# A change to a kernel

A Trainium2 kernel in raw Bass. Each change is traced through the code before it is run; then its result is given, and at the end why.

## The inputs

From the reference program:

~~~python
D_MODEL = 1024
BATCH = 1
SEQ = 256
DEPTH = 1
DEC_BATCH = 8
DEC_SEQ = 1
PAST_LEN = 256
PAGE_SIZE = 128
HEAD_DIM = 64
NSA_HEADS = 8
NSA_KV_HEADS = 2
NSA_GROUP = NSA_HEADS // NSA_KV_HEADS
CMP_BLOCK = 32
CMP_STRIDE = 16
CMP_HIDDEN = 256
SEL_BLOCK = 64
N_SEL = 8
WINDOW = 512
NSA_Q_BLOCK = 64
MOBA_HEADS = 8
MOBA_BLOCK = 256
MOBA_TOPK = 3
MOBA_Q_BLOCK = 32
N_EXPERTS = 32
TOP_K = 4
D_FF = D_MODEL
SWIGLU_LIMIT = 7.0
SWIGLU_ALPHA = 1.702
MOE_BLOCK = 128
ROPE_THETA = 10000.0
EPS = 1e-6
NEG = -1e30
POS_BIG = 1e30
kernel_name = 'nsa_moba_gated_hybrid_moe_step'
~~~

The reference program's inputs, by name, type and shape:

~~~text
x_prompt: float32 [1, 256, 1024]
x_sample: float32 [8, 1, 1024]
cache_nsa_cmp_k: float32 [20, 128, 2, 64]
cache_nsa_cmp_v: float32 [20, 128, 2, 64]
cache_nsa_sel_k: float32 [20, 128, 2, 64]
cache_nsa_sel_v: float32 [20, 128, 2, 64]
cache_nsa_win_k: float32 [8, 256, 2, 64]
cache_nsa_win_v: float32 [8, 256, 2, 64]
cache_moba_k: float32 [20, 128, 8, 64]
cache_moba_v: float32 [20, 128, 8, 64]
page_table: int32 [8, 2]
norm_attn: float32 [1024]
w_in: float32 [1024, 4888]
g_qa: float32 [64]
g_ka: float32 [3, 64]
g_kc: float32 [64]
cmp_pos_k: float32 [32, 64]
cmp_w1_k: float32 [2048, 256]
cmp_w2_k: float32 [256, 64]
cmp_pos_v: float32 [32, 64]
cmp_w1_v: float32 [2048, 256]
cmp_w2_v: float32 [256, 64]
g_qb: float32 [64]
g_kb: float32 [64]
w_up_a: float32 [512, 1024]
w_up_b: float32 [512, 1024]
w_out: float32 [1024, 1024]
norm_ffn: float32 [1024]
w_router: float32 [1024, 32]
b_router: float32 [32]
w_gu: float32 [32, 1024, 2048]
b_gu: float32 [32, 2048]
w_down: float32 [32, 1024, 1024]
b_down: float32 [32, 1024]
~~~

## The kernel

This version passes the check below. Parts that the changes do not touch are left out, as marked.

~~~python
from contextlib import ExitStack
import numpy as np
import concourse.bass as bass
from concourse import mybir
F32 = mybir.dt.float32
I32 = mybir.dt.int32
BF16 = mybir.dt.bfloat16
U32 = mybir.dt.uint32
ALU = mybir.AluOpType
ACT = mybir.ActivationFunctionType
X = mybir.AxisListType.X
P = 128
# ... lines 13 to 45 left out
def constants():
# ... lines 47 to 49 left out
    pos = np.zeros((P, NT))
# ... lines 51 to 57 left out
    parts["causal"] = np.concatenate([np.zeros((P, P)), np.where(p[None, :] > p[:, None], BIG, 0.0)], 1)
# ... lines 59 to 71 left out
    rz = np.zeros((P, 4, P))
# ... lines 73 to 100 left out
def build(nc, t, const_at, const_w):
    ctx = ExitStack()
    with ctx:
        total = 57040
        arena = ctx.enter_context(nc.sbuf_tensor("arena", [P, total], F32))
        banks = ctx.enter_context(nc.psum_tensor("banks", [P, 8, 512], F32))
# ... lines 107 to 178 left out
        def load_item(eng, n):
# ... lines 180 to 184 left out
            elif isinstance(item, tuple):
                _, names, pair = item
# ... lines 187 to 225 left out
        x_in, gain_in, n_root, n_scaled, n_turned = [sem(f"n_x{i}") for i in range(NT)], sem("n_gain"), sem("n_root"), sem("n_scaled"), sem("n_turned")
# ... lines 227 to 388 left out
        def rows_of(piece, e):
            kind, _, part = piece
# ... lines 391 to 606 left out
        def attend_pe(pe):
# ... lines 608 to 628 left out
            for part, rows, _ in pieces:
# ... lines 630 to 657 left out
            def turn_probs(u):
# ... lines 659 to 661 left out
                for x in range(2):
# ... lines 663 to 665 left out
                    for i, _, n, c in blocks_of(units[u]):
# ... lines 667 to 670 left out
            def unit_values(u):
# ... lines 672 to 680 left out
                if kind == "moba":
                    for i, _, n, _ in blocks_of(units[u]):
# ... lines 683 to 791 left out
        def attend_act(act):
# ... lines 793 to 807 left out
            for u in range(UNITS + 1):
                done = 0
                if u < UNITS:
                    for x in range(2):
                        for k, (i, _, n, c) in enumerate(blocks_of(units[u])):
# ... lines 813 to 896 left out
        def attend_dve(dve):
            copy_keys(dve, nc.vector.tensor_copy, (1,))
            dve.wait_ge(n_clear, CLEARED + 3)
            for i, dst in enumerate((kc_rows, vc_rows)):
                dve.wait_ge(packed_done, i + 1)
                for part, rows, _ in pieces:
# ... lines 903 to 961 left out
            def unit_min(u):
# ... lines 963 to 965 left out
                for x in range(2):
                    for k, (i, _, n, c) in enumerate(blocks_of(units[u])):
                        nc.vector.tensor_tensor_reduce(prob[u % 2][x][:, c:c + n], banks[:, 2 * (u % 2) + x, c:c + n], causal[:, 2 * P - n:2 * P],
                                                       1.0, 3e38, ALU.add, ALU.min, mins[u % 2][:, 2 * x + k:2 * x + k + 1]).then_inc(a_min, 1)
            def unit_scale(u):
# ... lines 971 to 977 left out
                for x in range(2):
                    for k, (i, _, n, c) in enumerate(blocks_of(units[u])):
# ... lines 980 to 1081 left out
        S = {n: sem("e_" + n) for n in names}
# ... lines 1083 to 1367 left out
        def keep_warm(n, bank):
            for _ in range(n):
# ... lines 1370 to 1581 left out
                    nc.tensor.matmul(banks[:, 7, 0:1], const("before"), over[:, 1:2], start=True, stop=True).then_inc(l_found, 1)
                if c == 3:
                    pe.wait_ge(l_wanted, 2)
                    nc.tensor.matmul(banks[:, 7, 1:2], const("before"), over[:, 3:4], start=True, stop=True)
# ... lines 1586 to 1914 left out
                        e = listed_expert(dve, k)
                        for i in range(NT):
                            last = nc.vector.tensor_scalar(past[:, i:i + 1], rank[:, i, bass.ds(e, 1)], over_base[:, bass.ds(k, 1)], None, ALU.subtract)
                        last.then_inc(o_past, 1)
                        dve.wait_ge(o_past, k + 1)
                        select(lambda i: past[:, i:i + 1])
                        picked(const("expert_of")[0:SPLIT, bass.ds(e, 1)], 0)
                        gain_rowsT(dve, m)
                        clip_product(dve, m)
                        product(dve, m)
                        select_by_slot(dve, k + PAIRS + 1, over_slot[:, bass.ds(k, 1)], k + 1)
                        dve.wait_ge(stored["y"], y_store_count)
                        dve.wait_ge(t_added, 6 * k + 6)
                        add_tokens(dve, 5 * k + 5)
        def cached(eng, b):
            for g in range(N_PAGES):
                page = eng.value_load(pages[0:1, 2 * b + g:2 * b + g + 1], min_val=0, max_val=t["cache_nsa_cmp_k"].shape[0] - 1)
                for kv, name in enumerate(("cache_nsa_cmp_k", "cache_nsa_cmp_v")):
                    for group in range(NSA_G):
                        eng.dma_start(cmp_rows[kv][64 * g:64 * g + 64, 1 + b, group].rearrange("p (two d) -> p two d", two=2),
                                      t[name][page].rearrange("(p two) g d -> p g two d", two=2)[:, group]).then_inc(cache_in, 16)
        with nc.Block() as block:
            @block.sync
            def _(sp):
                first, source = items[0](0)
                sp.dma_start(x[:, 0, :], t["x_prompt"][0, 0:P, :]).then_inc(x_in[0], 16)
                sp.dma_start(cst[:, 0:P], t["const"][:, 0:P]).then_inc(ident_in, 16)
                sp.dma_start(gain_rows, t["norm_attn"].rearrange("(c p) -> c p", p=P)).then_inc(gain_in, 16)
                sp.dma_start(first[:, 0:2, :], source[:, 0:2, :]).then_inc(half_in, 16)
                sp.dma_start(x[:, 1, :], t["x_prompt"][0, P:2 * P, :]).then_inc(x_in[1], 16)
                sp.dma_start(first[:, 2:4, :], source[:, 2:4, :]).then_inc(quarter_in, 16)
                sp.dma_start(first[:, 4:KC, :], source[:, 4:KC, :]).then_inc(ring_in[0], 16)
                sp.dma_start(x[0:DB, 2, :], t["x_sample"].rearrange("a b d -> (a b) d")).then_inc(x_in[2], 16)
                load_item(sp, 1)
                for i, v in enumerate([t["g_qa"], t["g_ka"][0], t["g_ka"][1], t["g_ka"][2], t["g_qb"], t["g_kb"], t["g_kc"]]):
                    sp.dma_start(head_gain[:, i, :], v.partition_broadcast(P)).then_inc(vec_in, 16)
                sp.dma_start(cst[:, P:const_w], t["const"][:, P:const_w]).then_inc(const_in, 16)
                sp.dma_start(pages[0:1, :], t["page_table"].rearrange("a b -> (a b)").unsqueeze(0)).then_inc(pages_in, 16)
                small_weights(sp)
                for n in range(2, RING):
                    load_item(sp, n)
                sp.wait_ge(pages_in, 16)
                def keep_kv(n):
                    sp.wait_ge(rope_done, n + 1)
                    for name, c, j in stores[n]:
                        p_out, s_out = t["p_" + name], t["s_" + name]
                        store(sp, p_out.rearrange("a (t p) h d -> p (a t) (h d)", p=P), tiles(raw[n])[:, :, c:c + KVA], n)
                        dst = s_out.rearrange("a b h d -> (a b) (h d)") if n == K_CMP else s_out[:, SEQ, :, :].rearrange("a h d -> a (h d)")
                        store(sp, dst, decoded(raw[n])[32 * j:32 * j + DB, :], n)
                for b in range(4):
                    cached(sp, b)
                for n in range(6):
                    sp.wait_ge(proj_done, 3 * (n + 1))
                    if n == 5:
                        sp.wait_ge(q_stored, 64)
                        for i in range(3):
                            sp.dma_start(query_pair(KEYS + i), q_rows[2 * i:2 * i + 2].rearrange("b n -> (b n)").partition_broadcast(P)).then_inc(q_in[0], 16)
                    load_item(sp, n + RING)
                    if n == 4:
                        sp.wait_ge(rope_done, Q_B + 1)
                        for j in range(4):
                            sp.dma_start(q_rows[:, P * j:P * j + P], decoded(raw[Q_B])[32 * j:32 * j + DB, :]).then_inc(q_stored, 16)
                    if n == 5:
                        sp.dma_start(query_pair(KEYS + 3), q_rows[6:8].rearrange("b n -> (b n)").partition_broadcast(P)).then_inc(q_in[1], 16)
                    if n == 1:
                        keep_kv(K_CMP)
                    if n == 2:
                        keep_kv(K_WIN)
                        prompt_rows(sp)
                sp.wait_ge(rope_done, 5)
                store(sp, t["p_k_b"].rearrange("a (t p) h d -> p (a t) (h d)", p=P), tiles(raw[0]), K_B)
                for j in range(4):
                    store(sp, t["s_k_b"].rearrange("a b h d -> (a b) (h d)")[:, P * j:P * j + P], decoded(raw[0])[32 * j:32 * j + DB, :], K_B)
                sp.wait_ge(tile_out, 4 * 5 + 2)
                sp.wait_ge(dec_out, 2 * 5 + 7)
                store(sp, t["p_v_b"].rearrange("a (t p) h d -> p (a t) (h d)", p=P), v_moba[:, 0:2, :], V_B)
                store(sp, t["s_v_b"].rearrange("a b h d -> (a b) (h d)"), v_moba[0:DB, 2, :], V_B)
                dense_loads(sp)
                experts_sp(sp)
            @block.tensor
# ... lines 1995 to 2002 stand in the diff
                def turn_x(i):
                    r = ROWS[i]
                    pe.wait_ge(n_scaled, i + 2)
                    for c in range(KC):
                        if i == 0 and c == KC // 2:
                            pe.wait_ge(n_root, 2)
                        out = banks[:, 2 * i + c // 4, P * (c % 4):P * (c % 4) + P] if i < 2 else banks[:, 6, DB * c:DB * c + DB]
                        mm = nc.tensor.transpose(out, x[0:r, i, P * c:P * c + P], ident[0:r, 0:r])
# ... lines 2011 to 2016 stand in the diff
                    def columns(c):
                        return weights[:, c, :].rearrange("p (g j d) -> p j g d", g=NSA_G, j=GRP) if n == Q_A else weights[:, c, :]
                    for i in range(2):
                        if n == 0:
                            pe.wait_ge(n_kept[i], 2)
                        if n == 0 and i == 0:
                            pe.wait_ge(half_in, 16)
                        elif i == 0:
                            pe.wait_ge(ring_in[n % RING], landed[n])
                        if n >= 2:
                            pe.wait_ge(tile_out, 4 * (n - 2) + 2 * i + 2)
                        out = banks[:, 2 * (n % 2) + i, 0:w]
                        if n == Q_A:
                            out = out.rearrange("p (j g d) -> p j g d", g=NSA_G, j=GRP)
                        for c in range(KC):
                            if n == 0 and i == 0 and c == 2:
                                pe.wait_ge(quarter_in, 16)
                            if n == 0 and i == 0 and c == KC // 2:
                                turn_x(1)
                                pe.wait_ge(ring_in[0], landed[0])
                            if n == 0 and i == 1 and c == KC // 2:
                                turn_x(2)
                            mm = nc.tensor.matmul(out, xnT[:, c, P * i:P * i + P], columns(c), start=(c == 0), stop=(c == KC - 1))
                        mm.then_inc(proj_done, 1)
                    if between is not None:
                        between()
                    if n == 0:
                        pe.wait_ge(n_kept[2], 2)
                    if n >= 2:
                        pe.wait_ge(dec_out, 2 * (n - 1) + [0, 0, 1, 3, 3, 3][n])
                    for c in range(KC):
                        for j in range(4):
                            q = min(w - P * j, P)
                            if q <= 0:
                                continue
                            out, part = banks[32 * j:32 * j + 32, 4 + n % 2, 0:q], weights[:, c, P * j:P * j + q]
                            if n == Q_A:
                                out, part = out.rearrange("p (g d) -> p g d", g=NSA_G), columns(c)[:, j]
                            mm = nc.tensor.matmul(out, xdT[:, c, :], part, start=(c == 0), stop=(c == KC - 1), tile_position=(0, 32 * j))
                    mm.then_inc(proj_done, 1)
                def turn(n):
                    pe.wait_ge(rope_done, n + 1)
                    row = raw[n % 4]
                    for k in range(jobs_of[n]):
                        job = jobs_before[n] + k
                        if job >= 2:
                            pe.wait_ge(p_copied, job - 1)
                        bank = banks[:, 6 + job % 2, :]
                        if n in (K_CMP, K_WIN):
                            c0 = 256 if n == K_CMP else 0
                            for i in range(2):
                                nc.tensor.transpose(bank[:, P * i:P * i + P], tiles(row)[:, i, c0:c0 + P], ident)
                            mm = nc.tensor.transpose(bank[:, 256:384], decoded(row), ident)
                        elif k < 2:
                            for j in range(2):
                                for i in range(2):
                                    c0 = P * (2 * k + j)
                                    mm = nc.tensor.transpose(bank[:, 256 * j + P * i:256 * j + P * i + P], tiles(row)[:, i, c0:c0 + P], ident)
                        else:
                            mm = nc.tensor.transpose(bank[:, 0:P], decoded(row), ident)
                        mm.then_inc(p_turned, 1)
                for n in range(5):
                    project(n)
                    for m in turned_in.get(n, []):
                        turn(m)
                project(V_B, lambda: turn(K_B))
                compress_pe(pe)
                attend_pe(pe)
                merge_pe(pe)
                experts_pe(pe)
            @block.scalar
            def _(act):
                act.wait_ge(n_clear, 1)
                nc.scalar.activation(small[:, 12:13], eps, ACT.Sqrt)
                def root_of(i):
                    r = ROWS[i]
                    act.wait_ge(x_in[i], 16)
                    if i == 0:
                        nc.scalar.activation(square_out[:, 0:D // 2], x[:, 0, 0:D // 2], ACT.Square, accum_out=sumsq[:, 0:1]).then_inc(n_sq, 1)
                    else:
# ... lines 2097 to 2178 left out
            def _(pool):
# ... lines 2180 to 2193 left out
            def _(dve):
# ... lines 2195 to 2292 left out
def kernel(**inputs):
# ... lines 2294 to 2306 left out
    return tuple(r.results[0][name] for name, _ in _OUTPUTS)
~~~

## The check

Each version is built for the chip and then run in the instruction-level simulator with its race detector on. The run must end, and the outputs must be finite and agree with the reference within bounds. A version can fail by a data race, a semaphore race, a deadlock, NaN or inf, wrong values, a read of memory that it has not written, or a refusal by the build. The simulator fills memory that was never written with NaN and refuses most reads of bytes that still belong to an earlier tile.

## Change 1, to the kernel above

~~~diff
--- before.py
+++ after.py
@@ -1995,8 +1995,10 @@
             def _(pe):
                 zeros = xdT.rearrange("p c b -> p (c b)")
                 pe.wait_ge(n_clear, 2)
-                for _ in range(6):
-                    nc.tensor.matmul(banks[:, 7, 0:256], zeros[:, 0:P], zeros, start=True, stop=True)
+                def keep_busy(n, bank):
+                    for _ in range(n):
+                        nc.tensor.matmul(banks[:, bank, 0:256], zeros[:, 0:P], zeros, start=True, stop=True)
+                keep_busy(5, 7)
                 pe.wait_ge(ident_in, 16)
                 pe.wait_ge(gain_in, 16)
                 nc.tensor.transpose(banks[:, 7, 256:256 + KC], gain_rows, ident[0:KC, 0:KC]).then_inc(n_turned, 1)
@@ -2011,6 +2013,7 @@
                         if c % 4 == 3:
                             mm.then_inc(n_turned, 1)
                 turn_x(0)
+                keep_busy(1, 5)
                 def project(n, between=None):
                     w = BLOCK_W[n]
                     weights = ring[:, n % RING, 0:KC * w].rearrange("p (c n) -> p c n", c=KC)
~~~

### Trace

1. Hunks in order.
   - Hunk 1 replaces six matmuls into `banks[:, 7, 0:256]` with a local function `keep_busy(n, bank)` and the call `keep_busy(5, 7)`. It touches bank 7 columns 0 to 255 and reads `zeros`, a view of `xdT`.
   - Hunk 2 adds `keep_busy(1, 5)` after `turn_x(0)`. This is one matmul into bank 5, columns 0 to 255, on all 128 partitions, with no semaphore.

2. Names. `keep_busy` is defined inside the tensor block before both calls. Its `for _ in range(n)` is local, and its `n` does not reach the `n` of `project` or `turn`. `zeros` is assigned on the block's first line. `keep_warm` is a different name, so nothing is shadowed.

3. Operands. The stationary operand `zeros[:, 0:P]` is 128 by 128 and the moving one is 128 by 256. `turn_x(2)` fills eight pieces of `DB` columns, and project's decoded matmul writes 32 rows from `xdT[:, c, :]`, so 8 x 32 = 256 agrees with the view. The output is 256 fp32 = 1024 bytes, half of a 2 KiB bank. The replaced matmuls had the same shapes and types, so only the bank is new.

4. Does dropping one of the six matmuls remove a value or a signal? None carries `then_inc`, and their results are zeros in bank 7, columns 0 to 255. The gain transpose lies at 256 to 263 and does not accumulate from them. The two waits on `ident_in` and `gain_in` stay. The first job of `turn` that uses bank 7 writes it by transposes, which overwrite. Five are as good as six.

5. Is `xdT` still zero, and initialised, at the new read? `pe.wait_ge(n_clear, 2)` precedes all the reads on the same queue. Its final contents come from the transposes of `turn_x(2)`, which go to bank 6. `turn_x(2)` is issued inside `project(0)` at i = 1, c = 4, well behind the new matmul.

6. Could the copy into `xdT` overtake the new read? `n_turned` counts 1 for the gain, 2 and 3 for tile 0, 4 and 5 for tile 1, 6 and 7 for tile 2. A copy of tile 2's bank 6 data needs at least count 6. The Trainium skill's TensorE page states that matmuls start and finish in program order, so at count 6 the added matmul has finished. The copy's own line is left out, but it cannot have its data earlier. Write after read is ordered.

7. Who holds bank 5 on TensorE? `turn_x(0)` writes banks 0 and 1 (`2 * i + c // 4`), `turn_x(1)` writes banks 2 and 3, and `turn_x(2)` writes bank 6. `project(0)` uses banks 0, 1 and 4. `project(1)` uses banks 2, 3 and 5, the last through `4 + n % 2`. The first printed user of bank 5 is therefore the decoded part of `project(1)`.

8. Does the zero matmul disturb that group? No group is open in bank 5 when it runs. For n = 1 each 32-partition group that runs starts with `start=(c == 0)`, which clears its quadrant's written bits and overwrites. In the quadrants that these groups write, the set bits left by the new matmul are gone by then, and the stale zeros are never added to. A later row, n = 3, waits on `dec_out` as before.

9. Does another engine read or write bank 5 at this time? The readers of the decoded rows follow `proj_done` of `project(1)`, later in the queue. While the added matmul runs, another engine may be reading tile 0's banks 0 and 1 or the gain columns in bank 7; bank 5 is apart from all of these. Bank 7 would have met the gain reader; the call does not use it.

10. One place is unprinted: `square_out`, the destination of ScalarE's `ACT.Square`, is defined in left-out lines. If it lay in banks 4 and 5 it would collide with the new matmul. Its location cannot be read here, and no printed line puts it in PSUM.

11. Does the added work block anything? It waits for nothing and signals nothing. The next wait, `pe.wait_ge(n_kept[0], 2)` in `project(0)`, depends on counts that `turn_x(0)` raised before it. `n_turned` totals are unchanged, so no cycle or altered threshold appears.

12. Weighing. The printed lines show no fault. The riskiest new access is the write to bank 5 between `turn_x(0)` and `project(0)`; the line that closes it is `4 + n % 2` with `start=(c == 0)`, which makes `project(1)` the first printed user and lets it overwrite. The residual doubt is a hidden scratch use of bank 5 by ScalarE or VectorE, which would be a bank conflict. The forecast is a pass.

Verdict before the run: it passes the check (chance of passing: 80 in 100).

### Result

The version passed the check. It also gave the right result on a Trainium2 chip.

## Why change 1 passed

A near version failed with a data race:

~~~text
PsumBankConflict: PSUM bank conflict (core 0): PE WRITE(banks) and the earlier DVE READ(banks) both use PSUM bank 7, partitions 0-31, and nothing orders them: the earlier instruction is DVE instruction #5 and engine PE is only synchronized with DVE instructions through #4.
Prior Instruction I-7689 : DVE TensorCopy wait:S[n_turned]>=1 out=[dt.float32@arena_set+40619:[[57040, 128], [1, 8]]] in=[dt.float32@banks_set+3840:[[4096, 128], [1, 8]]]  update:S[n_gain]++1
[cut]
~~~

From that version to this one:

~~~diff
--- before.py
+++ after.py
@@ -1996,8 +1996,8 @@
                 zeros = xdT.rearrange("p c b -> p (c b)")
                 pe.wait_ge(n_clear, 2)
-                def keep_busy(n):
+                def keep_busy(n, bank):
                     for _ in range(n):
-                        nc.tensor.matmul(banks[:, 7, 0:256], zeros[:, 0:P], zeros, start=True, stop=True)
-                keep_busy(5)
+                        nc.tensor.matmul(banks[:, bank, 0:256], zeros[:, 0:P], zeros, start=True, stop=True)
+                keep_busy(5, 7)
                 pe.wait_ge(ident_in, 16)
                 pe.wait_ge(gain_in, 16)
@@ -2014,5 +2014,5 @@
                             mm.then_inc(n_turned, 1)
                 turn_x(0)
-                keep_busy(1)
+                keep_busy(1, 5)
                 def project(n, between=None):
                     w = BLOCK_W[n]
~~~

The weak place is the zero matmul issued after `turn_x(0)`. VectorE may still be copying the transposed gain out of bank 7 at that moment. In the near version `keep_busy(1)` wrote `banks[:, 7, 0:256]`. The message names a PE write in bank 7 and DVE instruction #5, a TensorCopy with `wait:S[n_turned]>=1` that reads from element 3840 = 7 x 512 + 256, 8 columns. PE was synchronized with DVE only through #4, so the waits inside `turn_x(0)` did not cover the copy.

Columns 0 to 255 and 256 to 263 do not overlap, which does not help. The message judges by bank and partitions, and the Trainium skill's PSUM page says that two engines in one bank and quadrant collide even at disjoint columns.

`keep_busy(1, 5)` moves the write to bank 5. `keep_busy(5, 7)` stays in bank 7 but is issued ahead of the gain transpose, whose `n_turned` increment releases the copy. In the printed code bank 5 is next used by `project(1)` through `4 + n % 2`, and `start=(c == 0)` overwrites the zeros there. The run shows no conflict in bank 5, and the chip run gave the right result.

The trace in hindsight. The forecast was right. Step 9 decided it: "Bank 7 would have met the gain reader" is the near version's conflict, and the message's read at 3840 for 8 columns matches step 4's 256 to 263. The recount of step 6 holds: 1 for the gain, then two per tile, ending at 7. Steps 7 and 8 hold on banks. Left-out lines carried part of step 8 (which groups run in `project(1)` needs the value of `BLOCK_W`), of step 9 (the readers of the decoded rows) and of step 11 (what raises `n_kept`). Step 10's doubt, `square_out` in bank 5, is settled for this run: no conflict was reported.

To carry over. When filler matmuls are moved behind a transpose whose PSUM result another engine copies out, check whether a wait of TensorE covers that copy; if not, the filler needs such a wait or another bank or quadrant, since disjoint columns of the same bank and quadrant still collide.
